# A change to a kernel

A Trainium2 kernel in Tile. Each change is traced through the code before it is run; then its result is given, and at the end why.

## The inputs

From the reference program:

~~~python
D_MODEL = 1024
BATCH = 1
SEQ = 2048
DEPTH = 1
DEC_BATCH = 8
DEC_SEQ = 8
PAST_LEN = 4096
PAGE_SIZE = 128
HEAD_DIM = 64
D_ATTN = D_MODEL // 2
D_RWKV = D_MODEL - D_ATTN
N_HEADS = D_ATTN // HEAD_DIM
N_KV_HEADS = 2
GQA_GROUP = N_HEADS // N_KV_HEADS
D_KV = N_KV_HEADS * HEAD_DIM
WINDOW = 128
BLOCK = 128
ROPE_THETA = 10000.0
RWKV_HEADS = D_RWKV // HEAD_DIM
D_DECAY_LORA = 32
D_A_LORA = 32
D_GATE_LORA = 96
D_SHIFT = 3 * D_RWKV + D_DECAY_LORA + D_A_LORA + D_GATE_LORA
D_IN = D_ATTN + 2 * D_KV + D_SHIFT
D_FF = 2816
CONV_W = 3
RMS_EPS = 1e-6
GN_EPS = 64e-5
NEG_INF = -1e30
kernel_name = "hymba_swa_sink_rwkv7_convffn_step"
_drawn_inputs = setup_inputs
def setup_inputs(seed: int = 0) -> dict:
    key = jax.random.key(seed)
    ks = jax.random.split(key, 32)
    nrm = lambda i, shape, s: jax.random.normal(ks[i], shape, jnp.float32) * s
    unif = lambda i, shape, lo, hi: jax.random.uniform(ks[i], shape, jnp.float32, lo, hi)
    L = DEPTH
    return {
        "x_prompt": nrm(0, (BATCH, SEQ, D_MODEL), 1.0),
        "x_sample": nrm(1, (DEC_BATCH, DEC_SEQ, D_MODEL), 1.0),
        "cache_k_win": nrm(2, (L, DEC_BATCH, WINDOW, N_KV_HEADS, HEAD_DIM), 1.0),
        "cache_v_win": nrm(3, (L, DEC_BATCH, WINDOW, N_KV_HEADS, HEAD_DIM), 1.0),
        "state_shift": nrm(4, (L, DEC_BATCH, D_SHIFT), 1.0),
        "state_wkv": nrm(5, (L, DEC_BATCH, RWKV_HEADS, HEAD_DIM, HEAD_DIM), 0.3),
        "state_conv": nrm(6, (L, DEC_BATCH, CONV_W - 1, D_FF), 1.0),
        "g_pre_mix": 1.0 + nrm(7, (L, D_MODEL), 0.05),
        "w_in": nrm(8, (L, D_MODEL, D_IN), D_MODEL ** -0.5),
        "attn_sinks": nrm(9, (L, N_HEADS), 0.5),
        "mu_shift": unif(10, (L, D_SHIFT), 0.0, 1.0),
        "w0": unif(11, (L, D_RWKV), -1.5, 1.5),
        "w_decay_up": nrm(12, (L, D_DECAY_LORA, D_RWKV), 0.1),
        "a0": nrm(13, (L, D_RWKV), 0.1),
        "w_a_up": nrm(14, (L, D_A_LORA, D_RWKV), 0.1),
        "w_g_up": nrm(15, (L, D_GATE_LORA, D_RWKV), D_GATE_LORA ** -0.5),
        "k_k": 0.85 + nrm(16, (L, D_RWKV), 0.05),
        "k_a": 1.0 + nrm(17, (L, D_RWKV), 0.05),
        "r_k": nrm(18, (L, RWKV_HEADS, HEAD_DIM), 0.1),
        "gn_w": 1.0 + nrm(19, (L, D_RWKV), 0.05),
        "gn_b": nrm(20, (L, D_RWKV), 0.01),
        "w_out": nrm(21, (L, D_MODEL, D_MODEL), D_MODEL ** -0.5),
        "g_post_mix": 1.0 + nrm(22, (L, D_MODEL), 0.05),
        "g_pre_ffn": 1.0 + nrm(23, (L, D_MODEL), 0.05),
        "w_ffn_in": nrm(24, (L, D_MODEL, 2 * D_FF), D_MODEL ** -0.5),
        "conv_w": nrm(25, (L, CONV_W, D_FF), CONV_W ** -0.5),
        "conv_b": nrm(26, (L, D_FF), 0.01),
        "w_ffn_out": nrm(27, (L, D_FF, D_MODEL), D_FF ** -0.5),
        "g_post_ffn": 1.0 + nrm(28, (L, D_MODEL), 0.05),
    }
def setup_inputs(seed=0):
    import zlib
    import numpy as np
    out = dict(_drawn_inputs(seed))
    spreads = {}
    factors = {'attn_sinks': 8.0, 'k_k': 4.585, 'gn_b': 7.68, 'conv_b': 8.0}
    for name, (base, spread) in spreads.items():
        noise = np.random.default_rng([zlib.crc32(name.encode()), seed]).standard_normal(out[name].shape)
        drawn = base * np.exp(spread * noise) if base else spread * noise
        out[name] = __import__('jax').numpy.asarray(drawn.astype(out[name].dtype))
    for name, factor in factors.items():
        out[name] = (out[name] * factor).astype(out[name].dtype)
    return out
~~~

## The kernel

This version passes the check below. Parts that the changes do not touch are left out, as marked.

~~~python
import math
import numpy as np
import concourse.bass as bass
import concourse.tile as tile
from concourse import mybir
F32 = mybir.dt.float32
F32R = mybir.dt.float32r
I32 = mybir.dt.int32
AF = mybir.ActivationFunctionType
ALU = mybir.AluOpType
AX = mybir.AxisListType
PSUM = bass.MemoryType.PSUM
DRAM = bass.MemoryType.DRAM
D = 1024
KT = 8
HD = 64
NH = 8
WIN = 128
DB = 8
DS = 8
NS = DB * DS
FF = 2816
NF = FF // 128
DSH = 1696
RMS_EPS = 1e-6
GN_EPS = 64e-5
T = 256
CH = 64
NC_ = T // CH
TW = T + NS
NB = T // 128
CDEC = math.exp(-0.5)
NEG = -1e30
V_MU, V_W0, V_A0, V_KK, V_KA, V_RK, V_GW, V_GB, V_GPRE = 0, 14, 18, 22, 26, 30, 34, 38, 42
NV = 50
def rsqrt(nc, pool, out, src, scale, eps, n, p, tag="nr"):
    v = nc.vector
    x, t = [pool.tile([128, 8], F32, tag=tag, name=f"nr{i}", bufs=2)[:p, :n] for i in range(2)]
    v.tensor_scalar(out=x, in0=src, scalar1=scale, scalar2=eps, op0=ALU.mult, op1=ALU.add)
    v.tensor_scalar(out=out.bitcast(I32), in0=x.bitcast(I32), scalar1=1, scalar2=None, op0=ALU.arith_shift_right)
    v.tensor_scalar(out=out.bitcast(I32), in0=out.bitcast(I32), scalar1=-1.0, scalar2=float(0x5F3759DF), op0=ALU.mult, op1=ALU.add)
    for _ in range(3):
        v.tensor_tensor(out=t, in0=out, in1=out, op=ALU.mult)
        v.scalar_tensor_tensor(out=t, in0=t, scalar=-0.5, in1=x, op0=ALU.mult, op1=ALU.mult)
        v.scalar_tensor_tensor(out=out, in0=t, scalar=1.5, in1=out, op0=ALU.add, op1=ALU.mult)
class Seg:
    BUFS = {"k": 4, "v": 4, "bv": 4, "e": 6}
    def __init__(self, c0, n, nb, nl, cl, sfx, scanm, prev, nxt):
        self.c0, self.n, self.nb, self.nl, self.cl, self.sfx = c0, n, nb, nl, cl, sfx
        self.scanm, self.prev, self.next = scanm, prev, nxt
class Mixer:
    def __init__(self, tc, nc, a, seq, oT, pools):
        self.tc, self.nc, self.a, self.seq, self.oT = tc, nc, a, seq, oT
        self.cp, self.sp, self.gp, self.pp, self.dp = pools
        self.k_prev = None
        self.v_prev = None
        self.consts()
    def t2(self, name, w=512, p=128, dt=F32, tag="t2", bufs=None):
        t = self.sp.tile([128, w], dt, tag=tag, name=name, **({"bufs": bufs} if bufs else {}))
        return t if p == 128 else t[:p]
    def b4(self, shape, name):
        return self.sp.tile(shape, F32, tag="b4", name=name, bufs=8)
    def ps(self, name, tag="wk"):
        return self.pp.tile([128, 512], F32, tag=tag, name=name, bufs={"gm": 2, "in": 1, "at": 2, "wk": 2, "py": 1}[tag])
    def rsqrt(self, out, src, scale, eps, n, p=128, tag="nr"):
        rsqrt(self.nc, self.sp, out, src, scale, eps, n, p, tag)
    def consts(self):
        nc, cp, a = self.nc, self.cp, self.a
        for n in ("ident", "blockones", "wkmask", "ones"):
            t = cp.tile([128, 128], F32, name=n)
            nc.sync.dma_start(out=t, in_=a[n])
            setattr(self, n, t)
        for n, shape in (("amask", [128, 256]), ("sel", [128, 32]), ("sel2", [8, 512]), ("vec", [128, NV]),
# ... lines 74 to 76 left out
            t = cp.tile(shape, F32, name=n)
# ... lines 78 to 81 left out
        self.omu = cp.tile([128, 14], F32, name="omu")
        v.tensor_scalar(out=self.omu, in0=vec[:, V_MU:V_MU + 14], scalar1=-1.0, scalar2=1.0, op0=ALU.mult, op1=ALU.add)
        self.hw0 = cp.tile([128, 4], F32, name="hw0")
        v.tensor_scalar(out=self.hw0, in0=vec[:, V_W0:V_W0 + 4], scalar1=0.5, scalar2=None, op0=ALU.mult)
        self.ha0 = cp.tile([128, 4], F32, name="ha0")
        v.tensor_scalar(out=self.ha0, in0=vec[:, V_A0:V_A0 + 4], scalar1=0.5, scalar2=None, op0=ALU.mult)
        self.hka = cp.tile([128, 4], F32, name="hka")
        v.tensor_scalar(out=self.hka, in0=vec[:, V_KA:V_KA + 4], scalar1=0.5, scalar2=None, op0=ALU.mult)
        self.oka = cp.tile([128, 4], F32, name="oka")
        v.tensor_scalar(out=self.oka, in0=vec[:, V_KA:V_KA + 4], scalar1=-0.5, scalar2=1.0, op0=ALU.mult, op1=ALU.add)
        self.scanm = cp.tile([128, TW], F32, name="scanm")
# ... lines 93 to 95 left out
        self.carry = cp.tile([128, 14, 1], F32, name="carry")
        nc.gpsimd.memset(self.carry, 0.0)
        self.nshift = cp.tile([128, 14, 8], F32, name="nshift")
        nc.gpsimd.memset(self.nshift, 0.0)
        self.S = []
        for i in range(2):
            s = cp.tile([128, 4, 128], F32, name=f"S{i}")
            nc.vector.memset(s, 0.0)
            self.S.append(s)
        self.si = 0
    def vcol(self, base, i, p=128):
        return self.vec[:p, base + i:base + i + 1]
    def prep_x(self, t0, n, c0):
        nc, sp, a = self.nc, self.sp, self.a
        xhi, xlo = self.xhi, self.xlo
        nt = (n + 127) // 128
        ss = sp.tile([128, 4], F32, tag="ss", name="ss", bufs=2)
        w = min(n, 128)
        for i in range(nt):
            for h in range(2):
                xt = self.t2("xt", tag="xt", bufs=2)
                nc.sync.dma_start(out=xt[:w], in_=a["x"][t0 + 128 * i:t0 + 128 * i + w, 512 * h:512 * h + 512])
                nc.scalar.activation(out=xt[:w], in_=xt[:w], func=AF.Square, accum_out=ss[:w, 2 * h + i:2 * h + i + 1])
        nc.vector.tensor_tensor(out=ss[:w, :nt], in0=ss[:w, :nt], in1=ss[:w, 2:2 + nt], op=ALU.add)
        rs = sp.tile([128, 4], F32, tag="rs", name="rs", bufs=2)
        self.rsqrt(rs[:w, :nt], ss[:w, :nt], 1.0 / D, RMS_EPS, nt, w)
        pb = self.ps("rb_ps", "in")
        for i in range(nt):
            dg = sp.tile([128, 128], F32, tag="dg", name="dg", bufs=1)
            nc.vector.tensor_scalar(out=dg[:w, :w], in0=self.ident[:w, :w], scalar1=rs[:w, i:i + 1], scalar2=None, op0=ALU.mult)
            nc.tensor.matmul(pb[:, i * 128:i * 128 + w], self.ones[:w, :], dg[:w, :w], start=True, stop=True)
        rb = self.t2("rb", w=T, tag="rb", bufs=1)
        nc.scalar.copy(out=rb[:, :n], in_=pb[:, :n])
        for k in range(KT):
            xr = self.t2("xr", w=T, tag="xr", bufs=2)
            nc.sync.dma_start(out=xr[:, :n], in_=a["xT"][:, k, t0:t0 + n])
            nc.vector.scalar_tensor_tensor(out=xr[:, :n], in0=xr[:, :n], scalar=self.vcol(V_GPRE, k), in1=rb[:, :n],
                                           op0=ALU.mult, op1=ALU.mult)
            nc.scalar.copy(out=xhi[:, k, c0:c0 + n], in_=xr[:, :n])
            nc.vector.tensor_tensor(out=xlo[:, k, c0:c0 + n], in0=xr[:, :n], in1=xhi[:, k, c0:c0 + n].bitcast(F32), op=ALU.subtract)
    def gemm(self, src, m):
        nc, gp = self.nc, self.gp
        w = gp.tile([128, KT, 128], F32, tag="w", name="w", bufs=2)
        nc.sync.dma_start(out=w[:, :, :m], in_=src)
        wh = gp.tile([128, KT, 128], F32R, tag="wh", name="wh", bufs=2)
        wl = gp.tile([128, KT, 128], F32R, tag="wl", name="wl", bufs=2)
# ... lines 142 to 145 left out
        ps = self.ps("gm", "gm")
# ... lines 147 to 152 left out
    def f(self, s, tag, name, bufs):
        return self.sp.tile([128, s.n], F32, tag=tag + s.sfx, name=name + s.sfx, bufs=Seg.BUFS.get(tag, 1) if s.sfx else bufs)
    def shift(self, i, pss, tag, bufs):
        nc, sp = self.nc, self.sp
        outs = []
        m = pss[0].shape[0]
        for s, ps in zip(self.segs, pss):
            r3 = lambda t: t.rearrange("p (b l) -> p b l", l=s.nl)
            out = self.f(s, tag, tag, bufs)
            h = sp.tile([128, s.nb, s.nl + 1], F32, tag="h" + s.sfx, name="h", bufs=2)[:m]
            hm = self.f(s, "hm", "hm", 1)[:m]
            nc.scalar.copy(out=h[:, :, 1:], in_=r3(ps))
            nc.scalar.activation(out=hm, in_=ps, func=AF.Copy, scale=self.omu[:m, i:i + 1])
            nc.gpsimd.tensor_copy(out=h[:, :, 0:1], in_=s.prev[:m, i, :].unsqueeze(2))
            nc.gpsimd.tensor_copy(out=s.next[:m, i, :].unsqueeze(2), in_=h[:, :, s.nl:])
            nc.vector.scalar_tensor_tensor(out=r3(out[:m]), in0=h[:, :, 0:s.nl], scalar=self.vcol(V_MU, i, m), in1=r3(hm),
                                           op0=ALU.mult, op1=ALU.add)
            outs.append(out)
        return outs
    def rwkv_inputs(self):
# ... lines 173 to 175 left out
        for t in lo:
            nc.scalar.activation(out=t[0:32], in_=t[0:32], func=AF.Tanh)
        sg = self.shift(13, self.gemm(a["w_l"][:, :, 64:160], 96), "sg", 2)
        for s, t in zip(segs, sg):
            nc.scalar.activation(out=t[0:96], in_=t[0:96], func=AF.Tanh, scale=0.5)
            v.tensor_scalar(out=t[0:96], in0=t[0:96], scalar1=0.5, scalar2=0.5, op0=ALU.mult, op1=ALU.add)
            s.sg, s.AR, s.BK, s.V, s.EC, s.BV = t, [], [], [], [], []
        ks = []
# ... lines 184 to 191 left out
        for s, ps in zip(segs, pss):
# ... lines 193 to 200 left out
    def pair_inputs(self, s, p, k, r, vt, lo):
        nc, sp, v = self.nc, self.sp, self.nc.vector
# ... lines 203 to 214 left out
        e1 = sp.tile([128, n // s.cl, s.cl + 1], F32, tag="e1" + s.sfx, name="e1", bufs=2)
        nc.gpsimd.memset(e1[:, :, 0:1], 1.0)
        nc.scalar.activation(out=e1[:, :, 1:], in_=r3(L), func=AF.Exp)
        ec = sp.tile([128, n // s.cl], F32, tag="ec", name="ec", bufs=8)
        nc.gpsimd.tensor_copy(out=ec.unsqueeze(2), in_=e1[:, :, s.cl:])
        nc.scalar.activation(out=e2, in_=L, func=AF.Exp, scale=-1.0)
        ar = sp.tile([128, n // 64, 128], F32, tag="arbk" + s.sfx, name="ar", bufs=8 if s.sfx else 9)
        bk = sp.tile([128, n // 64, 128], F32, tag="arbk" + s.sfx, name="bk", bufs=8 if s.sfx else 9)
        half = lambda t, i: t[:, :, 64 * i:64 * i + 64].rearrange("p m (c t) -> p (m c) t", t=s.cl) if n > 64 and s.cl == 64 \
            else t[:, 0, 64 * i:64 * i + 64].rearrange("p (c t) -> p c t", t=s.cl)
        v.tensor_scalar(out=b1, in0=tha, scalar1=0.5, scalar2=0.5, op0=ALU.mult, op1=ALU.add)
        v.tensor_tensor(out=b1, in0=b1, in1=e2, op=ALU.mult)
        v.scalar_tensor_tensor(out=b1, in0=k, scalar=self.vcol(V_KK, p), in1=b1, op0=ALU.mult, op1=ALU.mult)
# ... lines 228 to 237 left out
        bv = self.f(s, "bv", "bv", 5)
        pb = self.ps("pbonus", "in")
        nc.tensor.matmul(pb[:, :n], self.blockones, rk, start=True, stop=True)
        v.tensor_tensor(out=bv, in0=vt, in1=pb[:, :n], op=ALU.mult)
        s.AR.append(ar), s.BK.append(bk), s.V.append(vt), s.EC.append(ec), s.BV.append(bv)
    def scores(self, ars, bks, mask, name):
        nc = self.nc
        G = self.b4([128, NH, 128], name)
        pe, po = self.ps("sc_e"), self.ps("sc_o")
        for p in range(4):
            nc.tensor.matmul(pe[:, 128 * p:128 * p + 128], bks[p][0:64], ars[p][0:64], start=True, stop=True)
            nc.tensor.matmul(po[:, 128 * p:128 * p + 128], bks[p][64:128], ars[p][64:128], start=True, stop=True)
        m = mask.unsqueeze(1).to_broadcast([128, 4, 128])
        Gv = G.rearrange("p (q e) t -> p e q t", e=2)
        for i, ps in enumerate((pe, po)):
            nc.vector.tensor_tensor(out=Gv[:, i], in0=ps.rearrange("p (q t) -> p q t", t=128), in1=m, op=ALU.mult)
        return G
    def invert(self, Gs, steps):
        nc, sp, v = self.nc, self.sp, self.nc.vector
        n = len(Gs)
        nb = n * 16
        dg = self.dp.tile([128, 1024], F32, tag="dg", name="dgr")
        for c, G in enumerate(Gs):
            for b in range(2):
                q = slice(32 * b, 32 * b + 32)
                eng = (nc.sync, nc.scalar)[b]
                dst = dg[16 * c + 8 * b:16 * c + 8 * b + 8, :].rearrange("h (s t) -> s h t", t=32)
                eng.dma_start(out=dst, in_=G[q, :, q])
        gb = self.b4([128, 32, 32], "gb")
        nc.sync.dma_start(out=gb[:nb], in_=dg[:nb, :].rearrange("q (s t) -> q s t", t=32))
        tt = self.b4([128, 32, 32], "tt")
        tmp = self.b4([128, 32, 32], "tmp")
        nc.gpsimd.memset(tt[:nb], 0.0)
        nc.gpsimd.memset(tt[:nb].rearrange("q s t -> q (s t)")[:, 0:1024:33], 1.0)
        for j in range(31):
            c0 = (j // steps) * steps
            i1 = min(32, c0 + steps)
            m, w = i1 - j - 1, j + 1 - c0
            if m == 0:
                continue
            col = gb[:nb, j, j + 1:i1].unsqueeze(2).to_broadcast([nb, m, w])
            row = tt[:nb, j, c0:j + 1].unsqueeze(1).to_broadcast([nb, m, w])
            v.tensor_tensor(out=tmp[:nb, 0:m, 0:w], in0=col, in1=row, op=ALU.mult)
            v.tensor_tensor(out=tt[:nb, j + 1:i1, c0:j + 1], in0=tt[:nb, j + 1:i1, c0:j + 1], in1=tmp[:nb, 0:m, 0:w], op=ALU.subtract)
        xx = tmp
        nc.scalar.copy(out=xx[:nb], in_=tt[:nb].rearrange("q s t -> q t s"))
        dx = self.dp.tile([128, 1024], F32, tag="dx", name="dxr")
        nc.sync.dma_start(out=dx[:nb, :], in_=xx[:nb].rearrange("q s t -> q (s t)"))
        full = steps == 32
        if full:
            dt = self.dp.tile([128, 1024], F32, tag="dt", name="dtr")
            nc.scalar.dma_start(out=dt[:nb, :], in_=tt[:nb].rearrange("q s t -> q (s t)"))
        for c, G in enumerate(Gs):
            for b in range(2):
                q = slice(32 * b, 32 * b + 32)
                rows = slice(16 * c + 8 * b, 16 * c + 8 * b + 8)
                nc.sync.dma_start(out=G[q, :, q], in_=dx[rows, :].rearrange("h (s t) -> s h t", t=32))
            if full:
                t11 = sp.tile([32, NH, 32], F32, tag="t11", name="t11", bufs=2)
                nc.scalar.dma_start(out=t11, in_=dt[16 * c:16 * c + 8, :].rearrange("h (s t) -> s h t", t=32))
                pz = self.ps("pz", "wk")
                for h in range(NH):
                    nc.tensor.matmul(pz[32:64, 32 * h:32 * h + 32], G[0:32, h, 32:64], t11[:, h, :], start=True, stop=True)
                zt = sp.tile([64, 256], F32, tag="zt", name="zt", bufs=2)
                nc.scalar.copy(out=zt[32:64], in_=pz[32:64, 0:256])
                for h in range(NH):
                    nc.tensor.matmul(pz[0:32, 256 + 32 * h:256 + 32 * h + 32], zt[32:64, 32 * h:32 * h + 32], G[32:64, h, 32:64],
                                     start=True, stop=True)
                nc.scalar.activation(out=G[0:32, :, 32:64], in_=pz[0:32, 256:512].rearrange("p (h t) -> p h t", t=32),
                                     func=AF.Copy, scale=-1.0)
    def bk_tok(self, bks, name):
        nc = self.nc
        ps = self.ps("bkt")
        for p in range(4):
            nc.tensor.transpose(ps[:, 128 * p:128 * p + 128], bks[p], self.ident)
        t = self.t2(name, tag="bkt", bufs=2)
        nc.scalar.copy(out=t, in_=ps)
        return t
    def solve(self, G, uv, state):
        nc = self.nc
        pr = self.ps("pr")
        for p in range(4):
            for i, (l, r) in enumerate(state(p)):
                nc.tensor.matmul(pr[0:64, 128 * p:128 * p + 128], l, r, start=p == 0 and i == 0, stop=False)
            for h in (2 * p, 2 * p + 1):
                q = slice(64 * h, 64 * h + 64)
                nc.tensor.matmul(pr[0:64, q], G[64:128, h, 0:64], uv[64:128, q], start=False, stop=h == NH - 1)
        rhs = self.t2("rhs", tag="rhs", bufs=2)[0:64]
        nc.vector.tensor_copy(out=rhs, in_=pr[0:64])
        pu = self.ps("pu")
        for h in range(NH):
            q = slice(64 * h, 64 * h + 64)
            nc.tensor.matmul(pu[0:64, q], G[0:64, h, 0:64], rhs[:, q], start=True, stop=True)
        nc.vector.tensor_scalar(out=uv[0:64], in0=pu[0:64], scalar1=-1.0, scalar2=None, op0=ALU.mult)
    def outputs(self, py, G, uv, state):
        nc = self.nc
        for p in range(4):
            for i, (l, r) in enumerate(state(p)):
                nc.tensor.matmul(py[:, 128 * p:128 * p + 128], l, r, start=p == 0 and i == 0, stop=False)
            for h in (2 * p, 2 * p + 1):
                q = slice(64 * h, 64 * h + 64)
                nc.tensor.matmul(py[:, q], G[:, h, 64:128], uv[:, q], start=False, stop=h == NH - 1)
    def chain(self, s, Gs):
        nc, sp, v = self.nc, self.sp, self.nc.vector
        AR, BK, V, EC = s.AR, s.BK, s.V, s.EC
        ys = []
        uvs = {}
        for c in range(NC_):
            if c % 2 == 0:
                pv = self.ps("vt")
                for p in range(4):
                    nc.tensor.transpose(pv[:, 128 * p:128 * p + 128], V[p][:, CH * c:CH * c + 128], self.ident)
                for i in range(2):
                    uv = self.t2("uv", tag="uv", bufs=3)
                    nc.scalar.copy(out=uv[64:128], in_=pv[64 * i:64 * i + 64])
                    uvs[c + i] = uv
                y = self.t2("y", tag="y", bufs=2)
                ys.append(y)
            uv, G = uvs[c], Gs[c]
            bkt = self.bk_tok([b[:, c, :] for b in BK], "bkt")
            S, Sn = self.S[self.si], self.S[1 - self.si]
            self.si = 1 - self.si
            self.solve(G, uv, lambda p: [(AR[p][:, c, 0:64], S[:, p, :])])
            pS = self.ps("pS")
            for p in range(4):
                nc.tensor.matmul(pS[:, 128 * p:128 * p + 128], bkt[:, 128 * p:128 * p + 128], uv[:, 128 * p:128 * p + 128], start=True, stop=True)
            if c % 2 == 0:
                py = self.ps("py", "py")
            self.outputs(y_rows(py, c), G, uv, lambda p: [(AR[p][:, c, 64:128], S[:, p, :])])
            pS4 = pS.rearrange("q (p d) -> q p d", d=128)
            for e in range(2):
                q = slice(64 * e, 64 * e + 64)
                v.tensor_tensor(out=Sn[q, :, q], in0=pS4[q, :, q], in1=S[q, :, q], op=ALU.add)
                for p in range(4):
                    nc.scalar.activation(out=Sn[q, p, q], in_=Sn[q, p, q], func=AF.Copy, scale=EC[p][q, c:c + 1])
            if c % 2 == 1:
                nc.scalar.copy(out=y, in_=py)
        return ys
    def groupnorm(self, y, w=128):
        nc, sp, v = self.nc, self.sp, self.nc.vector
        y3 = y[:w].rearrange("q (h d) -> q h d", d=HD)
        st = sp.tile([128, 8], F32, tag="st", name="st", bufs=4)[:w]
        v.tensor_reduce(out=st, in_=y3, op=ALU.add, axis=AX.X)
        v.tensor_scalar(out=st, in0=st, scalar1=1.0 / HD, scalar2=None, op0=ALU.mult)
        v.tensor_tensor(out=y3, in0=y3, in1=st.unsqueeze(2).to_broadcast([w, 8, HD]), op=ALU.subtract)
        sq = self.t2("sq", tag="rhs", bufs=2)[:w]
        nc.scalar.activation(out=sq, in_=y[:w], func=AF.Square)
        var = sp.tile([128, 8], F32, tag="st", name="var", bufs=4)[:w]
        v.tensor_reduce(out=var, in_=sq.rearrange("q (h d) -> q h d", d=HD), op=ALU.add, axis=AX.X)
        rs = sp.tile([128, 8], F32, tag="st", name="rsg", bufs=4)[:w]
        self.rsqrt(rs, var, 1.0 / HD, GN_EPS, 8, w, "nrg")
        v.tensor_tensor(out=y3, in0=y3, in1=rs.unsqueeze(2).to_broadcast([w, 8, HD]), op=ALU.mult)
    def finish(self, ys, s, t0):
        nc, v = self.nc, self.nc.vector
        n, BV, sg = s.n, s.BV, s.sg
        for p in range(4):
            pt = self.ps("pt", "wk")
            for i, y in enumerate(ys):
                w = min(128, n - 128 * i)
                nc.tensor.transpose(pt[:, 128 * i:128 * i + w], y[:w, 128 * p:128 * p + 128], self.ident[:w, :w])
            o = self.t2("fin", w=T, tag="fin", bufs=2)
            nc.scalar.activation(out=o[:, :n], in_=pt[:, :n], func=AF.Identity, scale=self.vcol(V_GW, p), bias=self.vcol(V_GB, p))
            nc.gpsimd.tensor_tensor(out=o[:, :n], in0=o[:, :n], in1=BV[p], op=ALU.add)
            pg = self.ps("pg", "wk")
            nc.tensor.matmul(pg[:, :n], self.g_up[:, 128 * p:128 * p + 128], sg[0:96], start=True, stop=True)
            v.tensor_tensor(out=o[:, :n], in0=o[:, :n], in1=pg[:, :n], op=ALU.mult)
            nc.sync.dma_start(out=self.oT[4 + p, :, t0:t0 + n], in_=o[:, :n])
    def qkv(self, g):
        nc, sp, a, v = self.nc, self.sp, self.a, self.nc.vector
        segs = self.segs
        for s in segs:
# ... lines 409 to 412 left out
            s.q = sp.tile([128, 4, s.n], F32, tag="q" + s.sfx, name="q", bufs=1)
# ... lines 414 to 425 left out
        for s, ps in zip(segs, self.gemm(a["w_all"][17], 128)):
# ... lines 427 to 429 left out
            s.vts = sp.tile([w, s.n // w, 128], F32, tag="vt" + s.sfx, name="vts", bufs=1 if s.sfx else 2)
# ... lines 431 to 434 left out
    def softmax(self, s, w, sink, nh, kw):
        nc, sp, v = self.nc, self.sp, self.nc.vector
        small = lambda n: sp.tile([128, 8], F32, tag="sm", name=n, bufs=10)[:w, :nh]
        m, nm, es, den = small("m"), small("nm"), small("es"), small("den")
# ... lines 439 to 450 left out
        nc, sp, v = self.nc, self.sp, self.nc.vector
# ... lines 452 to 497 left out
    def sample_attend(self, sg):
        nc, sp, a, v = self.nc, self.sp, self.a, self.nc.vector
# ... lines 500 to 504 left out
        qs = sp.tile([128, DB, 4, DS], F32, tag="qs", name="qs", bufs=1)
# ... lines 506 to 508 left out
        for hb in range(2):
            s = sp.tile([128, 2, 192], F32, tag="ssc", name="ssc", bufs=1)
# ... lines 511 to 540 left out
    def sample_rwkv(self, s):
        nc, sp, a, v = self.nc, self.sp, self.a, self.nc.vector
        SAR, SBK, V, SEC = [t[:, 0, :] for t in s.AR], [t[:, 0, :] for t in s.BK], s.V, s.EC
        G = self.scores(SAR, SBK, self.smask, "Gs")
        self.invert([G], DS)
        pv = self.ps("svt")
        for p in range(4):
            nc.tensor.transpose(pv[:64, 128 * p:128 * p + 128], V[p], self.ident)
        uv = self.t2("uvs", tag="uv", bufs=3)
        nc.scalar.copy(out=uv[64:128], in_=pv[0:64])
        bkt = self.bk_tok(SBK, "bkts")
        bm = self.b4([128, DB, 64], "bm")
        nc.scalar.dma_start(out=bm, in_=a["bmask"])
        sts, ams = [], []
        for p in range(4):
            st = self.b4([128, DB, 128], "st0")
            nc.gpsimd.memset(st, 0.0)
            nc.sync.dma_start(out=st[0:64, :, 0:64], in_=a["s0T"][p, 0:64])
            nc.sync.dma_start(out=st[64:128, :, 64:128], in_=a["s0T"][p, 64:128])
            sts.append(st)
        def masked(p, x):
            am = sp.tile([128, DB, 64], F32, tag="rhs", name="am", bufs=2)
            v.tensor_tensor(out=am, in0=SAR[p][:, x:x + 64].unsqueeze(1).to_broadcast([128, DB, 64]), in1=bm, op=ALU.mult)
            return [(am[:, b, :], sts[p][:, b, :]) for b in range(DB)]
        self.solve(G, uv, lambda p: masked(p, 0))
        py = self.ps("spy", "py")
        self.outputs(py[0:64], G, uv, lambda p: masked(p, 64))
        y = self.t2("ysm", tag="y", bufs=2)
        nc.scalar.copy(out=y[0:64], in_=py[0:64])
        rm = sp.tile([128, DB], F32, tag="rm", name="rm", bufs=1)
        nc.scalar.dma_start(out=rm, in_=a["rowm2"])
        for p in range(4):
            um = self.b4([128, DB, 128], "um")
            v.tensor_tensor(out=um, in0=uv[:, 128 * p:128 * p + 128].unsqueeze(1).to_broadcast([128, DB, 128]),
                            in1=rm.unsqueeze(2).to_broadcast([128, DB, 128]), op=ALU.mult)
            st = sp.tile([128, DB, 64], F32, tag="st1", name="st1", bufs=1)
            nc.sync.dma_start(out=st, in_=a["s0T"][p])
            for hb in range(2):
                pS = self.ps("spS")
                nc.tensor.matmul(pS, bkt[:, 128 * p:128 * p + 128], um[:, 4 * hb:4 * hb + 4].rearrange("q b d -> q (b d)"),
                                 start=True, stop=True)
                p4 = pS.rearrange("q (b d) -> q b d", d=128)
                for e in range(2):
                    q = slice(64 * e, 64 * e + 64)
                    o = st[q, 4 * hb:4 * hb + 4, :]
                    v.tensor_tensor(out=o, in0=p4[q, :, q], in1=o, op=ALU.add)
            v.tensor_tensor(out=st, in0=st, in1=SEC[p].unsqueeze(2).to_broadcast([128, DB, 64]), op=ALU.mult)
            nc.sync.dma_start(out=a["o_wkv_s"][p], in_=st)
        self.groupnorm(y, NS)
        self.finish([y], s, self.seq)
    def start(self, g, sample):
        gp = self.gp
        pr = Seg(0, T, 1, T, CH, "", self.scanm[:, 0:T], self.carry, self.carry)
        sm = Seg(T, NS, DB, DS, DS, "_s", self.scanm[:, T:TW], self.sshift, self.nshift)
        self.segs = [pr, sm] if sample else [pr]
        self.xhi = gp.tile([128, KT, TW], F32R, tag="xhi", name="xhi", bufs=1)
        self.xlo = gp.tile([128, KT, TW], F32R, tag="xlo", name="xlo", bufs=1)
        self.prep_x(T * g, T, 0)
        if sample:
            self.prep_x(self.seq, NS, T)
    def group(self, g, sample, last, nxt):
        nc, a = self.nc, self.a
        pr, sm = self.segs[0], self.segs[-1]
# ... lines 604 to 614 left out
        if sample:
# ... lines 616 to 619 left out
            ks = self.sp.tile([NS, 128], F32, tag="dg", name="ks", bufs=1)
# ... lines 621 to 626 left out
        if last:
            nc.scalar.dma_start(out=a["o_k"], in_=pr.kx[:, T - 128:T])
            nc.scalar.dma_start(out=a["o_v"], in_=pr.vts[:, NB - 1, :])
            nc.scalar.dma_start(out=a["o_shift"], in_=self.carry[:, :, 0])
            S = self.S[self.si]
            for e in range(2):
                q = slice(64 * e, 64 * e + 64)
                nc.scalar.dma_start(out=a["o_wkv"][q], in_=S[q, :, q])
def y_rows(y, c):
    return y[64 * (c % 2):64 * (c % 2) + 64]
def mix_phase(tc, nc, a, seq, oT):
    with tc.tile_pool(name="cp", bufs=1) as cp, tc.tile_pool(name="sp", bufs=2) as sp, tc.tile_pool(name="gp", bufs=2) as gp, \
            tc.tile_pool(name="pp", bufs=2, space=PSUM) as pp, tc.tile_pool(name="dp", bufs=2, space=DRAM) as dp:
        m = Mixer(tc, nc, a, seq, oT, (cp, sp, gp, pp, dp))
        ng = seq // T
        smp = [g == ng - 1 for g in range(ng)]
        m.start(0, smp[0])
        for g in range(ng):
            m.group(g, smp[g], g == ng - 1, (g + 1, smp[g + 1]) if g + 1 < ng else None)
def split_weights(nc, pool, src, bufs, parts=None):
    w = pool.tile([128, D], F32, tag="w", name="w", bufs=3)
    nc.sync.dma_start(out=w, in_=src)
    wh = pool.tile([128, D], F32R, tag="wh", name="wh", bufs=bufs)
    wl = pool.tile([128, D], F32R, tag="wl", name="wl", bufs=bufs)
    nc.scalar.copy(out=wh, in_=w)
    nc.gpsimd.tensor_tensor(out=wl, in0=w, in1=wh.bitcast(F32), op=ALU.subtract)
    return wh, wl
def out_phase(tc, nc, a, seq, oT, x2, xn):
    v = nc.vector
    n = seq + NS
    with tc.tile_pool(name="co", bufs=1) as cp, tc.tile_pool(name="so", bufs=2) as sp, tc.tile_pool(name="po", bufs=2, space=PSUM) as pp:
        ident = cp.tile([128, 128], F32, name="ident")
        nc.scalar.dma_start(out=ident, in_=a["ident"])
        gs = []
        for i in range(2):
            g = cp.tile([128, D], F32, name=f"g{i}")
# ... lines 663 to 665 left out
        t = lambda name, bufs=2: sp.tile([128, D], F32, tag=name, name=name, bufs=bufs)
        k3 = lambda x: x.rearrange("p (k t) -> p k t", t=128)
        def rms(parts, w):
            ss = sp.tile([128, 2], F32, tag="ss", name="ss", bufs=4)
            j = t("junk", 1)
            for i, x in enumerate(parts):
                nc.scalar.activation(out=j[:w, 0:x.shape[1]], in_=x, func=AF.Square, accum_out=ss[:w, i:i + 1])
            if len(parts) == 2:
                v.tensor_tensor(out=ss[:w, 0:1], in0=ss[:w, 0:1], in1=ss[:w, 1:2], op=ALU.add)
            r = sp.tile([128, 1], F32, tag="rs", name="rs", bufs=4)
            rsqrt(nc, sp, r[:w], ss[:w, 0:1], 1.0 / D, RMS_EPS, 1, w)
            return r[:w]
        for o in range(0, n, 128):
# ... lines 679 to 682 left out
            hi = sp.tile([128, D], F32R, tag="hi", name="hi", bufs=2)
            lo = sp.tile([128, D], F32R, tag="lo", name="lo", bufs=2)
# ... lines 685 to 687 left out
            for h in range(2):
                c = slice(512 * h, 512 * h + 512)
                ps = pp.tile([128, 512], F32, tag="mix", name="mix", bufs=4)
# ... lines 691 to 707 left out
            for h in range(2):
                pt = pp.tile([128, 512], F32, tag="pt", name="pt", bufs=2)
# ... lines 710 to 714 left out
class FFN:
    def __init__(self, tc, nc, a, seq, x2, xn, pools):
        self.tc, self.nc, self.a, self.seq, self.x2, self.xn = tc, nc, a, seq, x2, xn
        self.cp, self.sp, self.pp = pools
        cp = self.cp
        self.cw = cp.tile([128, NF, 4], F32, name="cw")
        nc.scalar.dma_start(out=self.cw, in_=a["cw"])
        self.sconv = cp.tile([128, NF, DB, 2], F32, name="sconv")
        nc.scalar.dma_start(out=self.sconv, in_=a["sconv"])
        self.gpost = cp.tile([128, D], F32, name="gpost")
        nc.scalar.dma_start(out=self.gpost, in_=a["gbc"][2])
        self.nconv = cp.tile([128, NF, DB, 2], F32, name="nconv")
        self.zcar = cp.tile([128, NF, 2], F32, name="zcar")
        nc.gpsimd.memset(self.zcar, 0.0)
    def ps(self, name, tag, bufs):
        return self.pp.tile([128, 512], F32, tag=tag, name=name, bufs=bufs)
    def weights(self, src):
        return split_weights(self.nc, self.sp, src, 7)
    def group(self, t0, n, sample):
        nc, sp, a, v = self.nc, self.sp, self.a, self.nc.vector
        np_ = n - (NS if sample else 0)
        tiles = [(o, min(128, n - o)) for o in range(0, n, 128)]
# ... lines 737 to 739 left out
        for k in range(KT):
            r = sp.tile([128, 576], F32, tag="xr", name="xr", bufs=2)
            nc.sync.dma_start(out=r[:, :n], in_=self.xn[k, :, t0:t0 + n])
            hi = sp.tile([128, 576], F32R, tag="xhi", name="xhi", bufs=10)
            lo = sp.tile([128, 576], F32R, tag="xlo", name="xlo", bufs=10)
# ... lines 745 to 747 left out
        accs = [sp.tile([128, D], F32, tag="acc", name="acc", bufs=5) for _ in tiles]
# ... lines 749 to 764 left out
        for acc, (o, w) in zip(accs, tiles):
            x = sp.tile([128, D], F32, tag="x2", name="x2", bufs=2)
            nc.sync.dma_start(out=x[:w], in_=self.x2[t0 + o:t0 + o + w, :])
            ss = sp.tile([128, 1], F32, tag="ss", name="ss", bufs=2)
            j = sp.tile([128, D], F32, tag="junk", name="junk", bufs=1)
            nc.scalar.activation(out=j[:w], in_=acc[:w], func=AF.Square, accum_out=ss[:w])
            r = sp.tile([128, 1], F32, tag="rs", name="rs", bufs=2)
# ... lines 772 to 775 left out
    def hidden(self, f, xhi, xlo, n, np_, blks, sample):
        nc, sp, a, v = self.nc, self.sp, self.a, self.nc.vector
# ... lines 778 to 791 left out
        z = sp.tile([128, 580], F32, tag="zz", name="zz", bufs=2)
        c = sp.tile([128, 576], F32, tag="c", name="c", bufs=2)
        nc.gpsimd.tensor_copy(out=z[:, 0:2], in_=self.zcar[:, f, :])
        zs = None
        if sample:
            zs = sp.tile([128, DB, DS + 2], F32, tag="zs", name="zs", bufs=2)
            nc.gpsimd.tensor_copy(out=zs[:, :, 0:2], in_=self.sconv[:, f])
        for ps, (o, w) in zip(pss[0], blks):
# ... lines 800 to 813 left out
        for ps, (o, w) in zip(pss[1], blks):
            v.tensor_tensor(out=c[:, o:o + w], in0=c[:, o:o + w], in1=ps[:, :w], op=ALU.mult)
        hh = sp.tile([128, 576], F32R, tag="hh", name="hh", bufs=4)
        hl = sp.tile([128, 576], F32R, tag="hl", name="hl", bufs=4)
# ... lines 818 to 820 left out
    def finish(self):
        self.nc.scalar.dma_start(out=self.a["o_conv"], in_=self.zcar)
        self.nc.scalar.dma_start(out=self.a["o_conv_s"], in_=self.nconv)
def ffn_phase(tc, nc, a, seq, x2, xn):
    with tc.tile_pool(name="cp2", bufs=1) as cp, tc.tile_pool(name="sp2", bufs=2) as sp, \
            tc.tile_pool(name="pp2", bufs=2, space=PSUM) as pp:
        m = FFN(tc, nc, a, seq, x2, xn, (cp, sp, pp))
        for t0 in range(0, seq, 512):
            last = t0 + 512 >= seq
            n = min(512, seq - t0) + (NS if last else 0)
            m.group(t0, n, last)
        m.finish()
def layout(inp):
# ... lines 834 to 844 left out
    tiles = [rw[:, 512 + 128 * p:640 + 128 * p] for p in range(4)]
    tiles += [rw[:, 128 * p:128 * p + 128] for p in range(4)]
    tiles += [rw[:, 1024 + 128 * p:1152 + 128 * p] for p in range(4)]
    hq = lambda h: w[:, 64 * h:64 * h + 64]
# ... lines 849 to 852 left out
    def shift_tiles(v):
        v = np.asarray(v, np.float32).reshape(-1, DSH)
        out = np.zeros((14, 128, v.shape[0]), np.float32)
        for p in range(4):
            out[p] = v[:, 512 + 128 * p:640 + 128 * p].T
            out[4 + p] = v[:, 128 * p:128 * p + 128].T
            out[8 + p] = v[:, 1024 + 128 * p:1152 + 128 * p].T
        out[12, :64] = v[:, 1536:1600].T
        out[13, :96] = v[:, 1600:].T
        return out
# ... lines 863 to 871 left out
    o["ssink"] = f(np.tile(np.repeat(sink.reshape(2, 4).T, DS, axis=0), (4, 1)))
# ... lines 873 to 893 left out
def constants(seq):
# ... lines 895 to 917 left out
    bm = np.zeros((128, DB, 64), np.float32)
# ... lines 919 to 924 left out
    pos = np.concatenate([np.arange(seq), np.tile(4096 + np.arange(DS), DB)]).astype(np.float32)
    ang = inv[:, None] * pos[None]
    cos, sin = np.cos(ang), np.sin(ang)
    o["cosT"] = np.ascontiguousarray(np.tile(cos, (4, 1)), dtype=np.float32)
    o["sinT"] = np.ascontiguousarray(np.concatenate([-sin, sin, -sin, sin], 0), dtype=np.float32)
    return o
def out_shapes(seq):
    return {"y": (seq + NS, D), "o_k": (128, 128), "o_v": (128, 128), "o_shift": (128, 14), "o_wkv": (128, 4, 64),
            "o_conv": (128, NF, 2), "o_k_s": (DB, WIN, 128), "o_v_s": (DB, WIN, 128), "o_shift_s": (128, 14, DB),
            "o_wkv_s": (4, 128, DB, HD), "o_conv_s": (128, NF, DB, 2)}
# ... lines 935 to 937 left out
    def unshift(t):
        t = t.transpose(1, 0, 2)
        rows = [t[4 + p] for p in range(4)] + [t[p] for p in range(4)] + [t[8 + p] for p in range(4)] + [t[12, :64], t[13, :96]]
        return np.concatenate(rows, 0).T
# ... lines 942 to 955 left out
def program(tc, nc, a, seq):
    with tc.tile_pool(name="xd", bufs=1, space=DRAM) as xd:
        oT = xd.tile([KT, 128, seq + NS], F32, name="oT")
        x2 = xd.tile([seq + NS, D], F32, name="x2d")
        xn = xd.tile([KT, 128, seq + NS], F32, name="xnd")
        mix_phase(tc, nc, a, seq, oT)
        out_phase(tc, nc, a, seq, oT, x2, xn)
        ffn_phase(tc, nc, a, seq, x2, xn)
def kernel(**inputs):
    import concourse.bacc as bacc
    from concourse.bass_utils import run_bass_kernel_spmd
    arrays, seq = layout(inputs)
    nc = bacc.Bacc("TRN2", target_bir_lowering=False, num_devices=1)
    a = {n: nc.dram_tensor("in_" + n, x.shape, mybir.dt.from_np(x.dtype), kind="ExternalInput").ap() for n, x in arrays.items()}
    for n, shape in out_shapes(seq).items():
        a[n] = nc.dram_tensor("out_" + n, shape, F32, kind="ExternalOutput").ap()
    with tile.TileContext(nc) as tc:
        program(tc, nc, a, seq)
    r = run_bass_kernel_spmd(nc, [{"in_" + n: x for n, x in arrays.items()}], core_ids=[0]).results[0]
    return assemble({n: r["out_" + n] for n in out_shapes(seq)}, inputs, seq)
~~~

## The check

Each version is built for the chip and then run in the instruction-level simulator with its race detector on. The run must end, and the outputs must be finite and agree with the reference within bounds. A version can fail by a data race, a semaphore race, a deadlock, NaN or inf, wrong values, a read of memory that it has not written, or a refusal by the build. The simulator fills memory that was never written with NaN and refuses most reads of bytes that still belong to an earlier tile. Tile gives a tile its slot at its first write; tiles of one tag take their slots in the order in which the code first writes them, while other ready work may be reordered; a deadlock over slots is found when the kernel is built.

## Change 1, to the kernel above

~~~diff
--- before.py
+++ after.py
@@ -99,7 +99,7 @@
         nc.gpsimd.memset(self.nshift, 0.0)
         self.S = []
         for i in range(2):
-            s = cp.tile([128, 4, 128], F32, name=f"S{i}")
+            s = cp.tile([128, 4, 64], F32, name=f"S{i}")
             nc.vector.memset(s, 0.0)
             self.S.append(s)
         self.si = 0
@@ -113,7 +113,7 @@
         w = min(n, 128)
         for i in range(nt):
             for h in range(2):
-                xt = self.t2("xt", tag="xt", bufs=2)
+                xt = self.t2("xt", tag="pT", bufs=2)
                 nc.sync.dma_start(out=xt[:w], in_=a["x"][t0 + 128 * i:t0 + 128 * i + w, 512 * h:512 * h + 512])
                 nc.scalar.activation(out=xt[:w], in_=xt[:w], func=AF.Square, accum_out=ss[:w, 2 * h + i:2 * h + i + 1])
         nc.vector.tensor_tensor(out=ss[:w, :nt], in0=ss[:w, :nt], in1=ss[:w, 2:2 + nt], op=ALU.add)
@@ -127,7 +127,7 @@
         rb = self.t2("rb", w=T, tag="rb", bufs=1)
         nc.scalar.copy(out=rb[:, :n], in_=pb[:, :n])
         for k in range(KT):
-            xr = self.t2("xr", w=T, tag="xr", bufs=2)
+            xr = self.t2("xr", w=T, tag="e", bufs=6)
             nc.sync.dma_start(out=xr[:, :n], in_=a["xT"][:, k, t0:t0 + n])
             nc.vector.scalar_tensor_tensor(out=xr[:, :n], in0=xr[:, :n], scalar=self.vcol(V_GPRE, k), in1=rb[:, :n],
                                            op0=ALU.mult, op1=ALU.mult)
@@ -160,7 +160,7 @@
             r3 = lambda t: t.rearrange("p (b l) -> p b l", l=s.nl)
             out = self.f(s, tag, tag, bufs)
             h = sp.tile([128, s.nb, s.nl + 1], F32, tag="h" + s.sfx, name="h", bufs=2)[:m]
-            hm = self.f(s, "hm", "hm", 1)[:m]
+            hm = self.f(s, "e", "hm", 6)[:m]
             nc.scalar.copy(out=h[:, :, 1:], in_=r3(ps))
             nc.scalar.activation(out=hm, in_=ps, func=AF.Copy, scale=self.omu[:m, i:i + 1])
             nc.gpsimd.tensor_copy(out=h[:, :, 0:1], in_=s.prev[:m, i, :].unsqueeze(2))
@@ -179,7 +179,8 @@
         for s, t in zip(segs, sg):
             nc.scalar.activation(out=t[0:96], in_=t[0:96], func=AF.Tanh, scale=0.5)
             v.tensor_scalar(out=t[0:96], in0=t[0:96], scalar1=0.5, scalar2=0.5, op0=ALU.mult, op1=ALU.add)
-            s.sg, s.AR, s.BK, s.V, s.EC, s.BV = t, [], [], [], [], []
+            s.sg, s.AR, s.BK, s.V, s.BV = t, [], [], [], []
+            s.EC = self.sp.tile([128, s.n // s.cl, 4], F32, tag="ec" + s.sfx, name="ec", bufs=2)
         ks = []
         pss = [self.ps("ss_ps", "in") for _ in segs]
         for p in range(4):
@@ -215,11 +216,10 @@
         e1 = sp.tile([128, n // s.cl, s.cl + 1], F32, tag="e1" + s.sfx, name="e1", bufs=2)
         nc.gpsimd.memset(e1[:, :, 0:1], 1.0)
         nc.scalar.activation(out=e1[:, :, 1:], in_=r3(L), func=AF.Exp)
-        ec = sp.tile([128, n // s.cl], F32, tag="ec", name="ec", bufs=8)
-        nc.gpsimd.tensor_copy(out=ec.unsqueeze(2), in_=e1[:, :, s.cl:])
+        nc.gpsimd.tensor_copy(out=s.EC[:, :, p:p + 1], in_=e1[:, :, s.cl:])
         nc.scalar.activation(out=e2, in_=L, func=AF.Exp, scale=-1.0)
-        ar = sp.tile([128, n // 64, 128], F32, tag="arbk" + s.sfx, name="ar", bufs=8 if s.sfx else 9)
-        bk = sp.tile([128, n // 64, 128], F32, tag="arbk" + s.sfx, name="bk", bufs=8 if s.sfx else 9)
+        ar = sp.tile([128, n // 64, 128], F32, tag="arbk" + s.sfx, name="ar", bufs=8 if s.sfx else 12)
+        bk = sp.tile([128, n // 64, 128], F32, tag="arbk" + s.sfx, name="bk", bufs=8 if s.sfx else 12)
         half = lambda t, i: t[:, :, 64 * i:64 * i + 64].rearrange("p m (c t) -> p (m c) t", t=s.cl) if n > 64 and s.cl == 64 \
             else t[:, 0, 64 * i:64 * i + 64].rearrange("p (c t) -> p c t", t=s.cl)
         v.tensor_scalar(out=b1, in0=tha, scalar1=0.5, scalar2=0.5, op0=ALU.mult, op1=ALU.add)
@@ -239,7 +239,7 @@
         pb = self.ps("pbonus", "in")
         nc.tensor.matmul(pb[:, :n], self.blockones, rk, start=True, stop=True)
         v.tensor_tensor(out=bv, in0=vt, in1=pb[:, :n], op=ALU.mult)
-        s.AR.append(ar), s.BK.append(bk), s.V.append(vt), s.EC.append(ec), s.BV.append(bv)
+        s.AR.append(ar), s.BK.append(bk), s.V.append(vt), s.BV.append(bv)
     def scores(self, ars, bks, mask, name):
         nc = self.nc
         G = self.b4([128, NH, 128], name)
@@ -316,27 +316,27 @@
     def solve(self, G, uv, state):
         nc = self.nc
         pr = self.ps("pr")
-        for p in range(4):
-            for i, (l, r) in enumerate(state(p)):
-                nc.tensor.matmul(pr[0:64, 128 * p:128 * p + 128], l, r, start=p == 0 and i == 0, stop=False)
-            for h in (2 * p, 2 * p + 1):
-                q = slice(64 * h, 64 * h + 64)
-                nc.tensor.matmul(pr[0:64, q], G[64:128, h, 0:64], uv[64:128, q], start=False, stop=h == NH - 1)
+        hq = [slice(64 * h, 64 * h + 64) for h in range(NH)]
+        for h in range(NH):
+            nc.tensor.matmul(pr[0:64, hq[h]], G[64:128, h, 0:64], uv[64:128, hq[h]], start=h == 0, stop=False)
+        for h in range(NH):
+            ls = state(h)
+            for i, (l, r) in enumerate(ls):
+                nc.tensor.matmul(pr[0:64, hq[h]], l, r, start=False, stop=h == NH - 1 and i == len(ls) - 1)
         rhs = self.t2("rhs", tag="rhs", bufs=2)[0:64]
         nc.vector.tensor_copy(out=rhs, in_=pr[0:64])
         pu = self.ps("pu")
         for h in range(NH):
-            q = slice(64 * h, 64 * h + 64)
-            nc.tensor.matmul(pu[0:64, q], G[0:64, h, 0:64], rhs[:, q], start=True, stop=True)
+            nc.tensor.matmul(pu[0:64, hq[h]], G[0:64, h, 0:64], rhs[:, hq[h]], start=True, stop=True)
         nc.vector.tensor_scalar(out=uv[0:64], in0=pu[0:64], scalar1=-1.0, scalar2=None, op0=ALU.mult)
     def outputs(self, py, G, uv, state):
         nc = self.nc
-        for p in range(4):
-            for i, (l, r) in enumerate(state(p)):
-                nc.tensor.matmul(py[:, 128 * p:128 * p + 128], l, r, start=p == 0 and i == 0, stop=False)
-            for h in (2 * p, 2 * p + 1):
-                q = slice(64 * h, 64 * h + 64)
-                nc.tensor.matmul(py[:, q], G[:, h, 64:128], uv[:, q], start=False, stop=h == NH - 1)
+        hq = [slice(64 * h, 64 * h + 64) for h in range(NH)]
+        for h in range(NH):
+            for i, (l, r) in enumerate(state(h)):
+                nc.tensor.matmul(py[:, hq[h]], l, r, start=h == 0 and i == 0, stop=False)
+        for h in range(NH):
+            nc.tensor.matmul(py[:, hq[h]], G[:, h, 64:128], uv[:, hq[h]], start=False, stop=h == NH - 1)
     def chain(self, s, Gs):
         nc, sp, v = self.nc, self.sp, self.nc.vector
         AR, BK, V, EC = s.AR, s.BK, s.V, s.EC
@@ -348,7 +348,7 @@
                 for p in range(4):
                     nc.tensor.transpose(pv[:, 128 * p:128 * p + 128], V[p][:, CH * c:CH * c + 128], self.ident)
                 for i in range(2):
-                    uv = self.t2("uv", tag="uv", bufs=3)
+                    uv = self.t2("uv", tag="uv", bufs=4)
                     nc.scalar.copy(out=uv[64:128], in_=pv[64 * i:64 * i + 64])
                     uvs[c + i] = uv
                 y = self.t2("y", tag="y", bufs=2)
@@ -357,19 +357,20 @@
             bkt = self.bk_tok([b[:, c, :] for b in BK], "bkt")
             S, Sn = self.S[self.si], self.S[1 - self.si]
             self.si = 1 - self.si
-            self.solve(G, uv, lambda p: [(AR[p][:, c, 0:64], S[:, p, :])])
+            es = lambda h: slice(64 * (h % 2), 64 * (h % 2) + 64)
+            se = sp.tile([128, 4, 64], F32, tag="se", name="se", bufs=2)
+            ec = EC[:, c, :].unsqueeze(2).to_broadcast([128, 4, 64])
+            nc.gpsimd.tensor_tensor(out=se, in0=S, in1=ec, op=ALU.mult)
+            self.solve(G, uv, lambda h: [(AR[h // 2][es(h), c, 0:64], S[es(h), h // 2, :])])
             pS = self.ps("pS")
-            for p in range(4):
-                nc.tensor.matmul(pS[:, 128 * p:128 * p + 128], bkt[:, 128 * p:128 * p + 128], uv[:, 128 * p:128 * p + 128], start=True, stop=True)
+            for h in range(NH):
+                nc.tensor.matmul(pS[es(h), 64 * (h // 2):64 * (h // 2) + 64], bkt[:, 64 * h:64 * h + 64], uv[:, 64 * h:64 * h + 64],
+                                 start=True, stop=True)
+            v.tensor_tensor(out=Sn, in0=pS[:, 0:256].rearrange("q (p d) -> q p d", d=64), in1=ec, op=ALU.mult)
+            v.tensor_tensor(out=Sn, in0=Sn, in1=se, op=ALU.add)
             if c % 2 == 0:
                 py = self.ps("py", "py")
-            self.outputs(y_rows(py, c), G, uv, lambda p: [(AR[p][:, c, 64:128], S[:, p, :])])
-            pS4 = pS.rearrange("q (p d) -> q p d", d=128)
-            for e in range(2):
-                q = slice(64 * e, 64 * e + 64)
-                v.tensor_tensor(out=Sn[q, :, q], in0=pS4[q, :, q], in1=S[q, :, q], op=ALU.add)
-                for p in range(4):
-                    nc.scalar.activation(out=Sn[q, p, q], in_=Sn[q, p, q], func=AF.Copy, scale=EC[p][q, c:c + 1])
+            self.outputs(y_rows(py, c), G, uv, lambda h: [(AR[h // 2][es(h), c, 64:128], S[es(h), h // 2, :])])
             if c % 2 == 1:
                 nc.scalar.copy(out=y, in_=py)
         return ys
@@ -546,25 +547,27 @@
         pv = self.ps("svt")
         for p in range(4):
             nc.tensor.transpose(pv[:64, 128 * p:128 * p + 128], V[p], self.ident)
-        uv = self.t2("uvs", tag="uv", bufs=3)
+        uv = self.t2("uvs", tag="uv", bufs=4)
         nc.scalar.copy(out=uv[64:128], in_=pv[0:64])
         bkt = self.bk_tok(SBK, "bkts")
         bm = self.b4([128, DB, 64], "bm")
         nc.scalar.dma_start(out=bm, in_=a["bmask"])
-        sts, ams = [], []
+        sts = []
         for p in range(4):
-            st = self.b4([128, DB, 128], "st0")
-            nc.gpsimd.memset(st, 0.0)
-            nc.sync.dma_start(out=st[0:64, :, 0:64], in_=a["s0T"][p, 0:64])
-            nc.sync.dma_start(out=st[64:128, :, 64:128], in_=a["s0T"][p, 64:128])
+            st = self.t2("st0", tag="uv", bufs=4).rearrange("q (b d) -> q b d", d=64)
+            nc.sync.dma_start(out=st, in_=a["s0T"][p])
             sts.append(st)
-        def masked(p, x):
-            am = sp.tile([128, DB, 64], F32, tag="rhs", name="am", bufs=2)
-            v.tensor_tensor(out=am, in0=SAR[p][:, x:x + 64].unsqueeze(1).to_broadcast([128, DB, 64]), in1=bm, op=ALU.mult)
-            return [(am[:, b, :], sts[p][:, b, :]) for b in range(DB)]
-        self.solve(G, uv, lambda p: masked(p, 0))
+        def masked(x):
+            ams = []
+            for p in range(4):
+                am = self.b4([128, DB, 64], "am")
+                v.tensor_tensor(out=am, in0=SAR[p][:, x:x + 64].unsqueeze(1).to_broadcast([128, DB, 64]), in1=bm, op=ALU.mult)
+                ams.append(am)
+            return lambda h: [(ams[h // 2][64 * (h % 2):64 * (h % 2) + 64, b, :], sts[h // 2][64 * (h % 2):64 * (h % 2) + 64, b, :])
+                              for b in range(DB)]
+        self.solve(G, uv, masked(0))
         py = self.ps("spy", "py")
-        self.outputs(py[0:64], G, uv, lambda p: masked(p, 64))
+        self.outputs(py[0:64], G, uv, masked(64))
         y = self.t2("ysm", tag="y", bufs=2)
         nc.scalar.copy(out=y[0:64], in_=py[0:64])
         rm = sp.tile([128, DB], F32, tag="rm", name="rm", bufs=1)
@@ -573,18 +576,13 @@
             um = self.b4([128, DB, 128], "um")
             v.tensor_tensor(out=um, in0=uv[:, 128 * p:128 * p + 128].unsqueeze(1).to_broadcast([128, DB, 128]),
                             in1=rm.unsqueeze(2).to_broadcast([128, DB, 128]), op=ALU.mult)
-            st = sp.tile([128, DB, 64], F32, tag="st1", name="st1", bufs=1)
-            nc.sync.dma_start(out=st, in_=a["s0T"][p])
-            for hb in range(2):
-                pS = self.ps("spS")
-                nc.tensor.matmul(pS, bkt[:, 128 * p:128 * p + 128], um[:, 4 * hb:4 * hb + 4].rearrange("q b d -> q (b d)"),
+            pS = self.ps("spS")
+            for e in range(2):
+                nc.tensor.matmul(pS[64 * e:64 * e + 64], bkt[:, 128 * p + 64 * e:128 * p + 64 * e + 64], um[:, :, 64 * e:64 * e + 64],
                                  start=True, stop=True)
-                p4 = pS.rearrange("q (b d) -> q b d", d=128)
-                for e in range(2):
-                    q = slice(64 * e, 64 * e + 64)
-                    o = st[q, 4 * hb:4 * hb + 4, :]
-                    v.tensor_tensor(out=o, in0=p4[q, :, q], in1=o, op=ALU.add)
-            v.tensor_tensor(out=st, in0=st, in1=SEC[p].unsqueeze(2).to_broadcast([128, DB, 64]), op=ALU.mult)
+            st = sts[p]
+            v.tensor_tensor(out=st, in0=pS.rearrange("q (b d) -> q b d", d=64), in1=st, op=ALU.add)
+            v.tensor_tensor(out=st, in0=st, in1=SEC[:, :, p].unsqueeze(2).to_broadcast([128, DB, 64]), op=ALU.mult)
             nc.sync.dma_start(out=a["o_wkv_s"][p], in_=st)
         self.groupnorm(y, NS)
         self.finish([y], s, self.seq)
@@ -628,10 +626,7 @@
             nc.scalar.dma_start(out=a["o_k"], in_=pr.kx[:, T - 128:T])
             nc.scalar.dma_start(out=a["o_v"], in_=pr.vts[:, NB - 1, :])
             nc.scalar.dma_start(out=a["o_shift"], in_=self.carry[:, :, 0])
-            S = self.S[self.si]
-            for e in range(2):
-                q = slice(64 * e, 64 * e + 64)
-                nc.scalar.dma_start(out=a["o_wkv"][q], in_=S[q, :, q])
+            nc.scalar.dma_start(out=a["o_wkv"], in_=self.S[self.si])
 def y_rows(y, c):
     return y[64 * (c % 2):64 * (c % 2) + 64]
 def mix_phase(tc, nc, a, seq, oT):
~~~

### Trace

1. The hunks in order.
- `S{i}` goes from `[128, 4, 128]` to `[128, 4, 64]`.
- `xt` moves to tag `pT` (bufs 2). `xr` moves to tag `e` (bufs 6). `hm` moves to `e` + suffix.
- `s.EC` becomes one tile `[128, n // cl, 4]`, tag `ec` + suffix, bufs 2. `pair_inputs` writes column `p`.
- `arbk` goes from 9 to 12 slots for the prompt.
- `solve` and `outputs` loop over heads, and the `state` operands have 64 rows.
- In `chain`, `uv` has 4 slots. There is a new `se` tile, the `pS` matmuls are per head, and the decay is applied on Pool and Vector.
- In `sample_rwkv`, `uvs` and four `st0` tiles share tag `uv` with bufs 4. The `am` tiles move to `b4`, `st1` is gone, and `spS` is a single bank per pair.
- `o_wkv` becomes one DMA of `S`.

2. Space, in bytes per partition. An `arbk` tile is 4·128·4 = 2048, so three more add 6144. One more `uv` slot adds 2048, and `se` adds 2·1024 = 2048. That is 10240 added. Removed are `xt` 4096, `xr` 2048, `hm` 1024 and `hm_s` 256, `st1` 2048, and half of two `S` tiles, 2048, for 11520. `ec` changes by a few hundred bytes at most. The `e` and `pT` declarations elsewhere lie in lines left out, so the total cannot be formed, but the printed lines show no growth.

3. `EC`. For the prompt it is `[128, 4, 4]`, and for the samples `[128, 8, 4]`. `nc.gpsimd.tensor_copy(out=s.EC[:, :, p:p + 1], in_=e1[:, :, s.cl:])` has shapes `[128, 4, 1]` and `[128, 8, 1]`. The four passes p = 0..3 fill every column before `chain` reads `EC[:, c, :]`. The suffix keeps the two sizes in separate slots. Every element read is written.

4. `chain` algebra. The old step was (pS + S)·ec per head. The new one is `pS·ec` plus `se = S·ec`. Head h sits at rows 64(h%2) and columns 64(h//2) of `pS`, and the output partitions match `S[es(h), h // 2, :]`. At c = 0, head 0 takes rows 0:64 and columns 0:64. At c = 2, `S` is buffer 0 again with the state of c = 1. At c = 3, head 7 takes rows 64:128 and columns 192:256. Pool reads only SBUF here, and each Vector instruction has at most one PSUM input. Removing the off-diagonal zeros is consistent, because the operands are sliced to 64 rows on both sides.

5. Accumulation flags in `solve`. The first matmul, h = 0, has `start=True` and clears bits over the bank and quadrants 0 and 1. The other heads' first writes go to other columns with clear bits and overwrite; the `state` matmuls then add. `outputs` starts with `state(0)`, i = 0, and clears only the quadrants of its row half. The bits are in order.

6. Do row tiles meet in one bank? In `solve`, `state(h)` alternates rows 0:64 and 64:128 into `pr`, whereas `scores` gives the two halves separate banks. The Trainium skill's PSUM page says that TensorE writes from different row tiles into one bank and quadrant can collide, and program order alone is not said to prevent it. This stands as a possible PSUM conflict at run time, visible only if the kernel builds.

7. Slots of tag `uv` in `sample_rwkv`. First `uv = self.t2("uvs", tag="uv", bufs=4)`, first written by `nc.scalar.copy(out=uv[64:128], in_=pv[0:64])`. Then p = 0..3 run `st = self.t2("st0", tag="uv", bufs=4)`, each first written by its `s0T` DMA. That is five tiles of one tag, in this write order: uvs, st0[0], st0[1], st0[2], st0[3]. Once any tiles of `chain` have been released, uvs takes one slot and st0[0..2] take the other three.

8. Which tile can give st0[3] a slot? Question: is uvs finished early? Its later accesses are `uv[64:128, hq[h]]` in `solve`, the write `out=uv[0:64]` at the end of `solve`, the reads in `outputs`, and `in0=uv[:, 128 * p:128 * p + 128]` in every `um` up to p = 3. So uvs lives past `solve`. Question: are st0[0..2] finished early? They are read in `solve` and `outputs`, and again as `st = sts[p]` up to `nc.sync.dma_start(out=a["o_wkv_s"][p], in_=st)`. They live even longer.

9. What does `solve` need? `masked(0)` returns operands from `sts[h // 2]`. For h = 0..5 these are st0[0..2]; for h = 6 and 7 they are `sts[3]`. Those sixteen matmuls into `pr` precede `rhs`, `pu` and the write of `uv[0:64]`, and `um` reads that write. Hence the DMA into st0[3] waits for a release among uvs and st0[0..2]. Each such release waits for work after `solve`, and `solve` waits for that DMA. The cycle has no exit whatever order the scheduler picks, since the fifth tile cannot enter before one of four live tiles leaves.

10. Could the count be off? `t2` passes `bufs` through, and every printed use of the tag says 4. `rearrange` on `st0` makes only a view. The old code had `st0` in `b4` with 8 slots and only one `uv`-tagged tile here, so nothing was stuck there. The count of five against four holds.

11. `b4` in the same function. G and `bm` live on; four `am` tiles for x = 0 make six. The four for x = 64 make ten in all, but the first four end with `solve`, which does not need the second set, so eight slots serve. `um` then follows after `outputs`. No cycle arises there.

12. `spS`: `um[:, :, 64 * e:64 * e + 64]` is 8·64 = 512 columns, one bank, written to rows 64e. It matches `st` as `[128, 8, 64]`. `o_wkv` is `(128, 4, 64)`, equal to `S`. Both shapes close.

13. Weighing. The slot cycle on tag `uv` is certain on every schedule and is found while the kernel is built, before any simulated access. The row-tile question of step 6 comes later and is only possible. The forecast is a deadlock: st0[3] waits for a slot that only work depending on st0[3] can free.

Verdict before the run: it deadlocks (chance of passing: 3 in 100).

### Result

The version deadlocked.

~~~text
DeadlockException: Deadlock detected!
Tile st0_15409 (needed by I-15410, InstDMACopy from kernel.py::558) is waiting for a slot of tag 'uv' of pool 'sp' (bufs=4); all of that tag's slots are held by st0_15403, st0_15405, st0_15407, uvs_15392.
If the tiles on a line above must be live at the same time, raise bufs= for their tag or give some of them another tag.
  line 967, in kernel: with tile.TileContext(nc) as tc:
~~~

## Why change 1 failed

Another version passed the same check. Against the failing version (the hunks that bear on the fault; 6 others are left out):

~~~diff
--- before.py
+++ after.py
@@ -541,30 +544,31 @@
                           in_=o.rearrange("p (j t) -> p j t", t=NS))
     def sample_rwkv(self, s):
         nc, sp, a, v = self.nc, self.sp, self.a, self.nc.vector
+        hh = [slice(0, 64), slice(64, 128)]
         SAR, SBK, V, SEC = [t[:, 0, :] for t in s.AR], [t[:, 0, :] for t in s.BK], s.V, s.EC
         G = self.scores(SAR, SBK, self.smask, "Gs")
         self.invert([G], DS)
         pv = self.ps("svt")
         for p in range(4):
             nc.tensor.transpose(pv[:64, 128 * p:128 * p + 128], V[p], self.ident)
-        uv = self.t2("uvs", tag="uv", bufs=4)
+        uv = self.t2("uvs", tag="bkt", bufs=2)
         nc.scalar.copy(out=uv[64:128], in_=pv[0:64])
         bkt = self.bk_tok(SBK, "bkts")
-        bm = self.b4([128, DB, 64], "bm")
+        bm = self.t2("bm", tag="pT", bufs=2).rearrange("q (b t) -> q b t", t=64)
         nc.scalar.dma_start(out=bm, in_=a["bmask"])
         sts = []
         for p in range(4):
-            st = self.t2("st0", tag="uv", bufs=4).rearrange("q (b d) -> q b d", d=64)
-            nc.sync.dma_start(out=st, in_=a["s0T"][p])
+            st = self.b4([128, DB, 128], "st0")
+            nc.gpsimd.memset(st, 0.0)
+            for q in hh:
+                nc.sync.dma_start(out=st[q, :, q], in_=a["s0T"][p, q])
             sts.append(st)
         def masked(x):
-            ams = []
-            for p in range(4):
-                am = self.b4([128, DB, 64], "am")
+            def state(p):
+                am = sp.tile([128, DB, 64], F32, tag="rhs", name="am", bufs=2)
                 v.tensor_tensor(out=am, in0=SAR[p][:, x:x + 64].unsqueeze(1).to_broadcast([128, DB, 64]), in1=bm, op=ALU.mult)
-                ams.append(am)
-            return lambda h: [(ams[h // 2][64 * (h % 2):64 * (h % 2) + 64, b, :], sts[h // 2][64 * (h % 2):64 * (h % 2) + 64, b, :])
-                              for b in range(DB)]
+                return [(am[:, b, :], sts[p][:, b, :]) for b in range(DB)]
+            return state
         self.solve(G, uv, masked(0))
         py = self.ps("spy", "py")
         self.outputs(py[0:64], G, uv, masked(64))
~~~

The rule comes from the message and from the stated slot behaviour: a tile takes its slot at its first write and keeps it until its last access. With `bufs=4`, tag `uv` in `sample_rwkv` gets five tiles that must be live together.

`uv = self.t2("uvs", tag="uv", bufs=4)` is written first by the copy into `uv[64:128]`. Four `st = self.t2("st0", tag="uv", bufs=4)` follow, each first written by `nc.sync.dma_start(out=st, in_=a["s0T"][p])`. The message names the holders as `uvs_15392` and three `st0` tiles, with `st0_15409` waiting at its `InstDMACopy`.

None of the four can leave. `solve` reads `sts[h // 2]`, so heads 6 and 7 need the fourth `st0`. `uv[0:64]` is written after those matmuls and is then read by `um`, and the first three `st0` tiles are read again as `st = sts[p]`. The DMA therefore waits for work that waits for the DMA.

The repair's `self.t2("uvs", tag="bkt", bufs=2)` and `self.b4([128, DB, 128], "st0")` remove the cycle. `bkt` then holds exactly `uvs` and `bkts`, and `b4` has eight slots. Moving `bm` to `pT` and `am` to `rhs` relieves `b4`. This is a cure, because the simultaneous demand now fits.

On a chip. The build stops while the instructions are being ordered, so no program exists and nothing reaches a chip.

The trace in hindsight. The forecast was right. Steps 7 to 9 decided it: five tiles against four slots, with the fourth `st0` needed before any holder can leave. The message lists the same four holders. One clause is false: step 8 says that `st0[0..2]` live even longer than `uvs`, but in the order of the code their last accesses are the `o_wkv_s` DMAs of p = 0 to 2, while `um` still reads `uvs` at p = 3. The cycle does not depend on this, because all four are needed after `solve`. Recounted: 10240 added against 11520 removed in step 2, sixteen matmuls for heads 6 and 7, ten `b4` tiles in step 11. Step 2 could not form a total because of left-out lines, and said so.

The row-tile doubt of step 6 is not run. The passing version's `masked` returns 128-row state operands for the samples, without the alternation of rows 0:64 and 64:128; its `solve` and `chain` are not printed, so what else is written to `pr` there cannot be told. The result settles only the slot doubt.

To carry over. When a change moves tiles to another tag, count the tiles of that tag that must be live together in first-write order, and check whether the last one is needed before any earlier one has its final read.
